# Attention value product: key tiles 12 to 15 moved from full fp32 matmuls to a three-pass split F32R product, with the operand buffers, spills and waits this needs

A Trainium2 kernel in raw Bass, reviewed for correctness before it was run.

## The reference

~~~python
import math
import jax, jax.numpy as jnp
from jax import lax
import numpy as np
D_MODEL = 1024
BATCH = 1
SEQ = 128
DEPTH = 1
DEC_BATCH = 1
DEC_SEQ = 2048
PAST_LEN = 128
GRID_W = 64
D_MIX = D_MODEL
D_ATT = D_MIX // 2
D_CONV = D_MIX - D_ATT
HEAD_DIM = 64
V_DIM = 2 * HEAD_DIM
N_ATT_HEADS = D_ATT // V_DIM
CONV_W = 3
ROPE_FREQS = HEAD_DIM // 4
ROPE_BASE = 10000.0
Q_BLOCK = 128
EPS = 1e-6
SPLITS = (D_ATT, D_ATT, D_ATT, D_ATT, D_CONV, D_CONV, D_CONV, D_CONV)
D_IN = sum(SPLITS)
kernel_name = "hymba_diffattn_shortconv_dit_step"
def _rms(x, w):
    xf = x.astype(jnp.float32)
    y = xf * lax.rsqrt(jnp.mean(xf * xf, axis=-1, keepdims=True) + EPS)
    return (y * w.astype(jnp.float32)).astype(x.dtype)
def _modulation(cvec, w_ada, b_ada):
    m = jax.nn.silu(cvec) @ w_ada + b_ada
    return jnp.split(m, 3, axis=-1)
def _lambda_init(layer):
    return 0.8 - 0.6 * math.exp(-0.3 * layer)
def _axial_rope_tables(n):
    rows = n // GRID_W
    t = jnp.arange(rows * GRID_W)
    row = (t // GRID_W).astype(jnp.float32)
    col = (t % GRID_W).astype(jnp.float32)
    inv = 1.0 / (ROPE_BASE ** (jnp.arange(ROPE_FREQS, dtype=jnp.float32) / ROPE_FREQS))
    ang_r = row[:, None] * inv
    ang_c = col[:, None] * inv
    shp = (1, n, 1, 1, ROPE_FREQS)
    return (jnp.cos(ang_r).reshape(shp), jnp.sin(ang_r).reshape(shp),
            jnp.cos(ang_c).reshape(shp), jnp.sin(ang_c).reshape(shp))
def _rope_half(x, cos, sin):
    x1, x2 = jnp.split(x, 2, axis=-1)
    cos = cos.astype(x.dtype)
    sin = sin.astype(x.dtype)
    return jnp.concatenate([x1 * cos - x2 * sin, x2 * cos + x1 * sin], axis=-1)
def _apply_axial_rope(x, tables):
    cos_r, sin_r, cos_c, sin_c = tables
    xr, xc = jnp.split(x, 2, axis=-1)
    return jnp.concatenate([_rope_half(xr, cos_r, sin_r), _rope_half(xc, cos_c, sin_c)], axis=-1)
def _diff_attention(q, k, v, lam):
    b, nq = q.shape[0], q.shape[1]
    nblk = nq // Q_BLOCK
    qb = q.reshape(b, nblk, Q_BLOCK, N_ATT_HEADS, 2, HEAD_DIM).swapaxes(0, 1)
    scale = HEAD_DIM ** -0.5
    def one(qblk):
        s = jnp.einsum('bqhmd,bkhmd->bhmqk', qblk, k).astype(jnp.float32) * scale
        p = jax.nn.softmax(s, axis=-1)
        a = p[:, :, 0] - lam * p[:, :, 1]
        return jnp.einsum('bhqk,bkhe->bqhe', a.astype(v.dtype), v)
    out = lax.map(one, qb)
    return out.swapaxes(0, 1).reshape(b, nq, N_ATT_HEADS, V_DIM)
def _short_conv(u, w, b):
    up = jnp.pad(u, ((0, 0), (1, 1), (0, 0)))
    return up[:, :-2] * w[0] + up[:, 1:-1] * w[1] + up[:, 2:] * w[2] + b
def _project(x, shift, scale, norm_w, w_in, q_norm_w, k_norm_w):
    b, n = x.shape[0], x.shape[1]
    h = _rms(x, norm_w) * (1 + scale) + shift
    z = h @ w_in
    idx = list(np.cumsum(SPLITS)[:-1])
    q, k, v, g_att, cb, cc, ch, g_conv = jnp.split(z, idx, axis=-1)
    q = _rms(q.reshape(b, n, N_ATT_HEADS, 2, HEAD_DIM), q_norm_w)
    k = _rms(k.reshape(b, n, N_ATT_HEADS, 2, HEAD_DIM), k_norm_w)
    v = v.reshape(b, n, N_ATT_HEADS, V_DIM)
    return q, k, v, g_att, cb, cc, ch, g_conv
def _finish(x, att, g_att, cb, cc, ch, g_conv, gate, subln_w, conv_w, conv_b, w_out, lam_init):
    b, n = x.shape[0], x.shape[1]
    att = _rms(att, subln_w) * (1.0 - lam_init)
    att = att.reshape(b, n, D_ATT) * jax.nn.silu(g_att)
    conv = cb * _short_conv(cc * ch, conv_w, conv_b) * jax.nn.silu(g_conv)
    y = jnp.concatenate([att, conv], axis=-1) @ w_out
    return x + gate * y
def setup_inputs(seed: int = 0) -> dict:
    key = jax.random.key(seed)
    ks = jax.random.split(key, 20)
    f = jnp.float32
    nrm = lambda k, s, sc: jax.random.normal(k, s, f) * sc
    return {
        "x_prompt": nrm(ks[0], (BATCH, SEQ, D_MODEL), 1.0),
        "x_sample": nrm(ks[1], (DEC_BATCH, DEC_SEQ, D_MODEL), 1.0),
        "cache_k": nrm(ks[2], (DEC_BATCH, DEPTH, PAST_LEN, N_ATT_HEADS, 2, HEAD_DIM), 1.0),
        "cache_v": nrm(ks[3], (DEC_BATCH, DEPTH, PAST_LEN, N_ATT_HEADS, V_DIM), 1.0),
        "c": nrm(ks[4], (DEC_BATCH, D_MODEL), 1.0),
        "c_ctx": nrm(ks[5], (D_MODEL,), 1.0),
        "norm_w": 1.0 + nrm(ks[6], (DEPTH, D_MODEL), 0.02),
        "w_ada": nrm(ks[7], (DEPTH, D_MODEL, 3 * D_MODEL), 0.5 * D_MODEL ** -0.5),
        "b_ada": nrm(ks[8], (DEPTH, 3 * D_MODEL), 0.02),
        "w_in": nrm(ks[9], (DEPTH, D_MODEL, D_IN), D_MODEL ** -0.5),
        "q_norm_w": 1.0 + nrm(ks[10], (DEPTH, HEAD_DIM), 0.02),
        "k_norm_w": 1.0 + nrm(ks[11], (DEPTH, HEAD_DIM), 0.02),
        "lambda_q1": nrm(ks[12], (DEPTH, HEAD_DIM), 0.1),
        "lambda_k1": nrm(ks[13], (DEPTH, HEAD_DIM), 0.1),
        "lambda_q2": nrm(ks[14], (DEPTH, HEAD_DIM), 0.1),
        "lambda_k2": nrm(ks[15], (DEPTH, HEAD_DIM), 0.1),
        "subln_w": 1.0 + nrm(ks[16], (DEPTH, V_DIM), 0.02),
        "conv_w": nrm(ks[17], (DEPTH, CONV_W, D_CONV), CONV_W ** -0.5),
        "conv_b": nrm(ks[18], (DEPTH, D_CONV), 0.02),
        "w_out": nrm(ks[19], (DEPTH, D_MIX, D_MODEL), D_MIX ** -0.5),
    }
def reference(x_prompt, x_sample, cache_k, cache_v, c, c_ctx, norm_w, w_ada, b_ada, w_in,
              q_norm_w, k_norm_w, lambda_q1, lambda_k1, lambda_q2, lambda_k2, subln_w,
              conv_w, conv_b, w_out):
    rope = _axial_rope_tables(x_sample.shape[1])
    xp = x_prompt
    xs = x_sample
    new_k = []
    new_v = []
    for i in range(DEPTH):
        lam_init = _lambda_init(i)
        lam = (jnp.exp(jnp.sum(lambda_q1[i].astype(jnp.float32) * lambda_k1[i].astype(jnp.float32)))
               - jnp.exp(jnp.sum(lambda_q2[i].astype(jnp.float32) * lambda_k2[i].astype(jnp.float32)))
               + lam_init)
        sh_c, sc_c, ga_c = _modulation(c_ctx, w_ada[i], b_ada[i])
        q, k, v, g_att, cb, cc, ch, g_conv = _project(xp, sh_c, sc_c, norm_w[i], w_in[i],
                                                      q_norm_w[i], k_norm_w[i])
        new_k.append(k)
        new_v.append(v)
        att = _diff_attention(q, k, v, lam)
        xp = _finish(xp, att, g_att, cb, cc, ch, g_conv, ga_c, subln_w[i], conv_w[i], conv_b[i],
                     w_out[i], lam_init)
        sh, sc, ga = _modulation(c, w_ada[i], b_ada[i])
        q, k, v, g_att, cb, cc, ch, g_conv = _project(xs, sh[:, None], sc[:, None], norm_w[i],
                                                      w_in[i], q_norm_w[i], k_norm_w[i])
        q = _apply_axial_rope(q, rope)
        k = _apply_axial_rope(k, rope)
        k_all = jnp.concatenate([k, cache_k[:, i].astype(k.dtype)], axis=1)
        v_all = jnp.concatenate([v, cache_v[:, i].astype(v.dtype)], axis=1)
        att = _diff_attention(q, k_all, v_all, lam)
        xs = _finish(xs, att, g_att, cb, cc, ch, g_conv, ga[:, None], subln_w[i], conv_w[i],
                     conv_b[i], w_out[i], lam_init)
    new_cache_k = jnp.stack(new_k, axis=1)
    new_cache_v = jnp.stack(new_v, axis=1)
    return (xp, xs, new_cache_k, new_cache_v)
_drawn_inputs = setup_inputs
def setup_inputs(seed=0):
    import zlib
    import numpy as np
    out = dict(_drawn_inputs(seed))
    spreads = {}
    factors = {'cache_k': 8.0,
     'cache_v': 8.0,
     'norm_w': 2.843,
     'q_norm_w': 8.0,
     'k_norm_w': 2.739,
     'lambda_q1': 8.0,
     'lambda_k1': 4.597,
     'lambda_q2': 64.0,
     'lambda_k2': 8.0,
     'subln_w': 64.0,
     'conv_b': 26.682}
    for name, (base, spread) in spreads.items():
        noise = np.random.default_rng([zlib.crc32(name.encode()), seed]).standard_normal(out[name].shape)
        drawn = base * np.exp(spread * noise) if base else spread * noise
        out[name] = __import__('jax').numpy.asarray(drawn.astype(out[name].dtype))
    for name, factor in factors.items():
        out[name] = (out[name] * factor).astype(out[name].dtype)
    return out
~~~

## The kernel before

This version passed the check below.

Parts that the change does not touch are left out, as marked.

~~~python
import math
from contextlib import ExitStack
import numpy as np
import concourse.bass as bass
from concourse import mybir
F32 = mybir.dt.float32
F32R = mybir.dt.float32r
ALU = mybir.AluOpType
ACT = mybir.ActivationFunctionType
AX = mybir.AxisListType
P = 128
D = 1024
DJ = D // P
SAMPLE, PROMPT, CACHE = 2048, 128, 128
T = SAMPLE + PROMPT
KEYS = SAMPLE + CACHE
KCOLS = KEYS + PROMPT
H = 4
HD = 64
N = 512
NG = -(-T // N)
GW = -(-T // (NG * 64)) * 64
GROUPS = [(g * GW, min(GW, T - g * GW)) for g in range(NG)]
TG = NG - 1
SPLIT = SAMPLE - GROUPS[TG][0]
XG = 256
XGROUPS = [(g * XG, XG) for g in range(SAMPLE // XG)] + [(SAMPLE, PROMPT)]
XN = len(XGROUPS)
ADA = [(0, 4), (4, 8), (8, 12), (12, 14), (14, 16)]
KT = KEYS // P
TILES = T // P
EPS = 1e-6
LAM_INIT = 0.8 - 0.6 * math.exp(-0.3 * 0)
BANKS = 5
QK_UNITS = 2 * NG
CV = 5
CV_UNITS = CV * NG
QT = SAMPLE // P
NORM_AT = {2: 0, 4: 1, 5: 2, 6: 3}
ITS = H * QT // 4
TGROUPS = [(0, 4), (4, 4), (8, 4), (12, 4), (16, 1)]
PIECES = [(0, 1024), (1024, 1792), (1792, KEYS)]
WIDE = [512, 384, 384]
PARTS = [(1, 1024, 1408), (1, 1408, 1792), (2, 1792, KEYS)]
S_COMB, S_TR, S_PV, S_OUT = 1, 2, 4, 5
GATE_ROWS = [(v, o) for v in range(2) for o in range(-1, DJ)]
GATE_CUT = [0, 6, 12, 18, 18]
NT = H * QT
WO0 = 5
def wait(eng, sem, value):
    if isinstance(value, int) and value <= 0:
        return
    eng.wait_ge(sem, value)
def hymba_layer(nc, a):
    spill = {}
    for name, shape in (("k", [H, 2, P, KCOLS]), ("q", [H, 2, P, T]), ("v", [H, P, TILES, P]),
                        ("ga", [H, P, T]), ("cv", [H, 2, P, T]), ("att", [H, P, T])):
        spill[name] = nc.dram_tensor(f"spill_{name}", shape, F32, kind="Internal").ap()
    ctx = ExitStack()
    with ctx:
        def sb(name, shape, dt=F32, c=ctx):
            return c.enter_context(nc.sbuf_tensor(name, shape, dt))
        def sem(name):
            return ctx.enter_context(nc.semaphore(name))
        ps = ctx.enter_context(nc.psum_tensor("ps", [P, 8, N], F32))
        cst = sb("cst", [P, 3, P])
        ident, ones, blk = cst[:, 0], cst[:, 1], cst[:, 2]
        small = sb("small", [P, 67])
        norm_w, qk_w, subln = small[:, 0:8], small[:, 8:10], small[:, 10:11]
# ... lines 70 to 79 left out
        lamc = sb("lamc", [P, 2])
        sublns = sb("sublns", [P, 1])
        qks = sb("qks", [P, 2])
        tick = sb("tick", [P, 1])
        stt = sb("stt", [P, 2, 8, 6])
        with ExitStack() as ectx:
            sc = sb("sc", [P, DJ, 32], F32, ectx)
            lamv = sb("lamv", [P, 4, HD], F32, ectx)
            lamj = sb("lamj", [P, 2, HD], F32, ectx)
        with ExitStack() as ectx:
            qsl = sb("qsl", [P, 2, GW], F32R, ectx)
            blkr = sb("blkr", [P, P], F32R, ectx)
        cb = sb("cb", [P, D])
        cw = sb("cw", [P, 4])
        with ExitStack() as actx:
            with ExitStack() as mctx:
                wad = sb("wad", [P, 16, DJ, P], F32, mctx)
                raw2 = sb("raw2", [P, 2, DJ, P], F32, mctx)
                modr = sb("modr", [P, 16 * P], F32, mctx)
                craw = sb("craw", [P, H * P], F32, mctx)
            hT = sb("hT", [P, 2, DJ, T], F32R, actx)
            with ExitStack() as qctx:
                sb("pad2", [P, 2, 2, DJ, P], F32, qctx)
                qx = sb("qx", [P, 8, N], F32, qctx)
                xt1 = sb("xt1", [P, 2, D], F32, qctx)
# ... lines 105 to 118 left out
            ep = sb("ep", [P, 2 * H * P], F32, uctx)
            stp = sb("stp", [P, 4, 2 * H], F32, uctx)
            sb("upad3", [P, 2 * T - 2 * H * P - 8 * H + 2 * P], F32, uctx)
            vp = sb("vp", [P, H, P], F32, uctx)
        with ExitStack() as bctx:
            kb = sb("kb", [P, 2, 2, KEYS], F32R, bctx)
            qb = sb("qb", [P, 4, 2, 2, P], F32R, bctx)
            sb("epad", [P, P], F32, bctx)
            e1 = sb("e1", [P, 2, KEYS], F32, bctx)
            e0 = sb("e0", [P, 4, KEYS], F32, bctx)
            with ExitStack() as kctx:
                kp = sb("kp", [P, H, T], F32R, kctx)
            at = sb("at", [P, 2, KT, 2 * P], F32, bctx)
            vb = sb("vb", [P, KT, P], F32, bctx)
            atto = sb("atto", [P, 2, 2 * P], F32, bctx)
            sb("spad", [P, 12 * 8 + 8 * H], F32, bctx)
            worw = sb("worw", [P, 2, DJ, P], F32, bctx)
            with ExitStack() as pctx:
                sb("vpad", [P, 6 * H * P], F32, pctx)
                sb("qpad", [P, 9 * H * P - P], F32, pctx)
                qp = sb("qp", [P, 2, 2 * H, P], F32R, pctx)
            wo = sb("wo", [P, DJ, 2, DJ, P], F32R, bctx)
        with ExitStack() as cctx:
            atr = sb("atr", [P, H, N], F32, cctx)
            csr = sb("csr", [P, 4, N], F32, cctx)
            sb("pad0", [P, 2 * KEYS - 8 * N], F32, cctx)
            mixc0 = sb("mixc0", [P, 2, H, N], F32R, cctx)
            gar = sb("gar", [P, H, N], F32, cctx)
            sb("pad1", [P, 2 * KEYS + 17 * P - 12 * N], F32, cctx)
            cy = sb("cy", [P, 2, N], F32, cctx)
            with ExitStack() as rctx:
                cr2a = sb("cr2a", [P, 2, N], F32, rctx)
            csh = sb("csh", [P, 2, N], F32R, cctx)
            sb("pad2a", [P, KEYS - 4 * N], F32, cctx)
            yo = sb("yo", [P, 4, N], F32, cctx)
# ... lines 154 to 272 left out
        den_done = sem("den_done")
        rden_done = sem("rden_done")
        rl_done = sem("rl_done")
        coef_done = sem("coef_done")
        e1_done = sem("e1_done")
        e1a_done = sem("e1a_done")
        e0_done = sem("e0_done")
        a_ready = sem("a_ready")
        a1_ready = sem("a1_ready")
        t_mm = sem("t_mm")
        t_act = sem("t_act")
        t_dve = sem("t_dve")
        pv_mm = sem("pv_mm")
        att_evac = sem("att_evac")
        att_stored = [sem(f"att_stored{i}") for i in range(2)]
        c_raw = [sem(f"c_raw{i}") for i in range(2)]
        c_whi = sem("c_whi")
        c_wlo = sem("c_wlo")
        c_at = sem("c_at")
        c_ga = sem("c_ga")
        c_mix = [sem(f"c_mix{i}") for i in range(2)]
        c_x = [sem(f"c_x{i}") for i in range(2)]
        c_sq = sem("c_sq")
        c_sqh = sem("c_sqh")
        c_sql = sem("c_sql")
# ... lines 298 to 312 left out
        V_UNITS = TILES
        QK0 = V_UNITS
        CV0 = V_UNITS + H * QK_UNITS
        ALL = CV0 + H * CV_UNITS
        CHUNKS = 32
        QKC, CVC = 4, 12
        CV_SLOT = [4, 1, 0, 2, 3]
        CV_RAW = [0, 1, 0, 1, 0]
# ... lines 321 to 324 left out
        def v_tiles(g):
            return range(max(0, 2 * g - 3), 2 * g - 1) if g < XN else range(2 * g - 3, TILES)
        def trbank(g):
            cnt = TGROUPS[g][1]
            return ps[:, 5 + g % 2, 0:cnt * P] if g < 4 else ps[:, 4, 3 * P:(3 + cnt) * P]
# ... lines 330 to 340 left out
        def _(sp):
# ... lines 342 to 372 left out
            for hl, src in ((0, vhi), (1, vlo)):
                sp.dma_start(spill["k"][:, hl, :, T:KCOLS].rearrange("h p t -> p h t"),
                             src.rearrange("p (h t) -> p h t", h=H)).then_inc(stored, 16)
            sp.wait_ge(mod_cp, len(ADA))
            sp.wait_ge(mod_tr, len(ADA))
            sp.wait_ge(w_lo, 4)
            for g in range(1, XN + 1):
# ... lines 380 to 385 left out
                if 2 <= g <= 3:
                    load_w(g + 2, g % 2)
                if g == 8:
                    sp.wait_ge(w_lo, 5)
                    load_w(6, 0)
                if g == XN:
                    sp.wait_ge(hlo_ready, XN)
                    sp.dma_start(scr[:, 0:2 * T], a["rope"]).then_inc(s_rope, 16)
                for t in v_tiles(g):
                    sp.wait_ge(z_used, t + 1)
                    sp.dma_start(spill["v"][:, :, t, :].rearrange("h p e -> p h e"),
                                 vout[t % 2].rearrange("p (h e) -> p h e", h=H)).then_inc(v_stored[t % 2], 16)
            sp.dma_start(a["new_v"], vout[(TILES - 1) % 2]).then_inc(aux_stored, 16)
            for h in range(H):
                for u in range(QK_UNITS):
                    c0, n = GROUPS[u % NG]
                    if u == 2:
                        sp.wait_ge(w_lo, 6 + 2 * h)
                        load_w(7 + 2 * h, 1)
                    if u == (7 if h < H - 1 else 5):
                        sp.wait_ge(w_lo, 7 + 2 * h)
                        load_w(8 + 2 * h, 0)
                    if h == H - 1 and u == 6:
                        sp.wait_ge(w_lo, CVC + 2)
                        load_w(CVC + 3, 1)
# ... lines 411 to 418 left out
                    for hl, src in ((0, qhi), (1, qlo)):
                        sp.dma_start(dst[h, hl, :, c0:c0 + n], src[u % 2][:, 0:n]).then_inc(q_stored[u % 2], 16)
            def load_q(t, head, col):
                for ver in range(2):
                    for hl in range(2):
                        half = HD * (hl ^ ver)
                        sp.dma_start(f32(qb[half:half + HD, t, ver]),
                                     spill["q"][head, hl, :, col:col + P].rearrange("(m d) t -> d m t", m=2))\
                            .then_inc(s_q[t], 16)
            def load_k(head):
                for hl in range(2):
                    for k0, k1, c0 in ((0, SAMPLE, 0), (SAMPLE, KEYS, T)):
                        sp.dma_start(f32(kb[HD * hl:HD * hl + HD, head % 2, :, k0:k1]),
                                     spill["k"][head, hl, :, c0:c0 + k1 - k0].rearrange("(m d) t -> d m t", m=2))\
                            .then_inc(s_k, 16)
            def load_v(head, part):
                j0, j1 = (0, 9) if part == 0 else (9, KT - 1)
                sp.dma_start(vb[:, j0:j1], spill["v"][head, :, j0:j1]).then_inc(s_v[part], 16)
                if part == 1:
                    sp.dma_start(vb[:, KT - 1], a["cache_v"][:, head * P:(head + 1) * P]).then_inc(s_v[part], 16)
            def load_prompt():
                for head in range(H):
                    for hl in range(2):
                        for ver in range(2):
                            half = HD * (hl ^ ver)
                            sp.dma_start(f32(qp[half:half + HD, ver, 2 * head:2 * head + 2]),
                                         spill["q"][head, hl, :, SAMPLE:T].rearrange("(m d) t -> d m t", m=2))\
                                .then_inc(s_p, 16)
                        sp.dma_start(f32(kp[HD * hl:HD * hl + HD, head, 0:2 * P].rearrange("p (m t) -> p m t", m=2)),
                                     spill["k"][head, hl, :, SAMPLE:T].rearrange("(m d) t -> d m t", m=2))\
                            .then_inc(s_p, 16)
            def load_prompt_v():
                sp.dma_start(vp[:], spill["v"][:, :, TILES - 1].rearrange("h p e -> p h e")).then_inc(s_vp, 16)
            def load_gate(i):
                f = next(f for f in range(H) if i < GATE_CUT[f + 1])
# ... lines 454 to 458 left out
                src = a["c_rows"][:, v] if o < 0 else a["w_gate"][o]
                sp.dma_start(raw[:, i % 2].rearrange("p j t -> p (j t)"), src).then_inc(s_gate[i % 2], 16)
            def store_conv(f, tg):
                c0, c1 = behind(tg)
                sp.wait_ge(cvc, 4 + 6 * (NG * f + tg) + 6)
                for hl, src in ((0, chi), (1, clo)):
                    sp.dma_start(spill["cv"][f, hl, :, c0:c1], src[:, 0:c1 - c0]).then_inc(stored, 16)
            def first_keys(k0, k1, c0, done):
                for hl in range(2):
                    sp.dma_start(f32(kb[HD * hl:HD * hl + HD, 0, :, k0:k1]),
                                 spill["k"][0, hl, :, c0:c0 + k1 - k0].rearrange("(m d) t -> d m t", m=2)).then_inc(done, 16)
            for f in range(H):
                c = CVC + CV * f
                for tg in range(NG):
# ... lines 473 to 479 left out
                    if tg < 3:
                        for i in range(GATE_CUT[f] + 2 * tg, min(GATE_CUT[f] + 2 * tg + 2, GATE_CUT[f + 1])):
                            load_gate(i)
                    sp.wait_ge(z_used, CV0 + CV_UNITS * f + CV * tg + 1)
                    sp.dma_start(spill["ga"][f, :, c0:c0 + n], gs[:, 0:n]).then_inc(aux_stored, 16)
                    if tg == 3 and f + 1 < H:
                        sp.wait_ge(g_done, GATE_CUT[f + 1])
# ... lines 487 to 525 left out
            def load_att(tg):
# ... lines 527 to 530 left out
                if tg == TG:
                    sp.wait_ge(p_stored, 16)
                sp.dma_start(atr[:, :, 0:n], spill["att"][:, :, c0:c0 + n].rearrange("h p t -> p h t")).then_inc(c_at, 16)
            def load_gates(tg):
                c0, n = GROUPS[tg]
                sp.dma_start(gar[:, :, 0:n], spill["ga"][:, :, c0:c0 + n].rearrange("h p t -> p h t")).then_inc(c_ga, 16)
            def load_mix(tg):
                c0, n = GROUPS[tg]
                par = tg % 2
                wait(sp, o_mm, DJ * (tg - 1))
                for hl in range(2):
                    sp.dma_start(f32(mixc[par][:, hl, :, 0:n]),
                                 spill["cv"][:, hl, :, c0:c0 + n].rearrange("f p t -> p f t")).then_inc(c_mix[par], 16)
            def load_x(tg):
                c0, n = GROUPS[tg]
# ... lines 546 to 548 left out
            for it in range(ITS):
                head = it // 4
                for t in range(4):
# ... lines 552 to 557 left out
                    if it % 4 == 0 and head > 0 and t == 2:
                        sp.wait_ge(pv_mm, 4 * it - 1)
                        load_v(head, 0)
                    if it % 4 == 0 and head > 0 and t == 3:
                        sp.wait_ge(pv_mm, 4 * it)
                        load_v(head, 1)
                    if it + 1 < ITS:
# ... lines 565 to 574 left out
            load_gates(1)
            sp.wait_ge(pv_mm, NT)
            sp.wait_ge(c_wlo, DJ)
            sp.wait_ge(p_stored, 16)
# ... lines 579 to 586 left out
                    load_x(tg + 1)
                c0, n = GROUPS[tg]
                for o in range(DJ):
                    sp.wait_ge(o_used, DJ * tg + o + 1)
                    sp.dma_start(a["y"][o, :, c0:c0 + n], yo[:, o % 4, 0:n]).then_inc(o_st[o % 4], 16)
            for i in range(4):
                sp.wait_ge(o_st[i], 16 * 2 * NG)
        @block.gpsimd
        def _(pool):
            pool.memset(sc[:], 0.0).then_inc(sc_zero, 1)
            pool.memset(eps[:], EPS).then_inc(zr_ready, 1)
            pool.memset(lamc[:, 0:1], 1.0).then_inc(p_t1, 1)
            pool.wait_ge(s_rope, 16)
            def qk_unit(h, u, unit=True, lo=True):
                k = QK_UNITS * h + u
                b = u % 2
                if unit:
                    n = GROUPS[u % NG][1]
                    t1, t2 = qt1[b][:, 0:n], qt2[b][:, 0:n]
                    cols = slice(GROUPS[u % NG][0], GROUPS[u % NG][0] + n)
                    if u == NG + 1:
                        pool.wait_ge(aux_stored, 16 * (h + 2))
                    pool.wait_ge(z_used, QK0 + k + 1)
                    wait(pool, q_hi, k - 1)
                    wait(pool, q_lo, k - 1)
                    pool.tensor_tensor(t1, qzn[b][:, 0:n], cosT[:, cols], ALU.mult).then_inc(p_t1, 1)
                    pool.wait_ge(sh_ready, k + 1)
                    pool.tensor_tensor(t2, t2, sinT[:, cols], ALU.mult).then_inc(p_t2, 1)
                    pool.wait_ge(p_t1, 1 + k + 1)
                    pool.wait_ge(p_t2, k + 1)
                    pool.tensor_tensor(t1, t1, t2, ALU.add).then_inc(zr_ready, 1)
                if lo:
                    n = GROUPS[(u - 1) % NG][1]
                    pool.wait_ge(q_hi, k)
                    if u > 2 or not isinstance(h, int) or h > 0:
                        pool.wait_ge(q_stored[1 - b], 32 * (5 * h + (u - 3) // 2 + 1))
                    pool.tensor_tensor(r32(qlo[1 - b][:, 0:n]), qt1[1 - b][:, 0:n], qhi[1 - b][:, 0:n], ALU.subtract)\
                        .then_inc(q_lo, 1)
# ... lines 625 to 634 left out
            def factors(n, t):
                b = t % 2
                pool.wait_ge(rden_done, n + 1)
                pool.tensor_tensor(stt[:, b, 6, 2:4], stt[:, b, 6, 0:2], lamc[:, :], ALU.mult).then_inc(rl_done, 1)
                pool.wait_ge(rl_done, n + 1)
                pool.tensor_tensor(three(stt[:, b, 7, :]), three(stt[:, b, 3, :]), bc(stt[:, b, 6, 2:4]), ALU.mult)\
                    .then_inc(coef_done, 1)
                pool.wait_ge(coef_done, n + 1)
                for c, k0, k1 in PARTS:
                    pool.tensor_tensor(e1[:, b, k0:k1], e1[:, b, k0:k1],
# ... lines 645 to 649 left out
                for i, (k0, k1) in enumerate(((1024, 1600), (1600, KEYS))):
                    pool.wait_ge(e1_done, 3 * n + 2 + i)
                    pool.wait_ge(e0_done, 3 * n + 2 + i)
                    add = pool.tensor_tensor(e0[:, t, k0:k1], e0[:, t, k0:k1], e1[:, b, k0:k1], ALU.add)
                add.then_inc(a1_ready, 1)
# ... lines 655 to 660 left out
        def _(pe):
            def spread(g):
# ... lines 663 to 668 left out
                for i in range(XGROUPS[g][1] // P):
                    mm = pe.matmul(ps[:, 5 + g % 2, i * P:(i + 1) * P], ones, dg[:, g % 2, i], start=True, stop=True)
                mm.then_inc(sum_mm, 1)
            def passes(out, slot_of, rhs_of, parts=None, ready=0, factors=None):
                todo = [(0, 0), (0, 1), (1, 0)]
# ... lines 674 to 754 left out
            def prompt_product():
                pe.wait_ge(pr_a, 2)
                pe.wait_ge(s_vp, 16)
                for h in range(H):
                    mm = pe.matmul(ps[:, 7, h * P:(h + 1) * P], vp[:, h], atp[:, h], start=True, stop=True)
                mm.then_inc(pr_mm, 1)
            def conv_unit(f, tg, s):
                c0, n = GROUPS[tg]
                if tg == 0:
                    pe.wait_ge(w_lo, CVC + CV * f + s + 1)
                pe.wait_ge(z_used, CV0 + CV_UNITS * f + CV * tg + s - 4)
                passes(ps[:, (CV0 + s) % BANKS, 0:n], lambda l, j: w[:, CV_SLOT[s], l, j, :],
                       lambda r, j: hT[:, r, j, c0:c0 + n])
# ... lines 768 to 790 left out
            def early_thirds(m):
# ... lines 792 to 794 left out
                else:
                    pe.wait_ge(z_used, ALL - 2)
                for ver in range(2):
                    mm = pe.matmul(early_third(m), qb[:, 0, ver, m], kb[:, 1, m, 0:WIDE[2]], start=(ver == 0), stop=(ver == 1))
                mm.then_inc(s_ctx, 1)
            for i in range(CV_UNITS):
                conv_unit(H - 1, i // CV, i % CV)
# ... lines 802 to 813 left out
            def transposes(n, t, g):
# ... lines 815 to 817 left out
                if g == 0:
                    pe.wait_ge(a_ready, n + 1)
                if g == 2:
                    pe.wait_ge(a1_ready, n + 1)
                if g == 1:
                    wait(pe, t_dve, n)
                else:
                    wait(pe, t_act, {0: 4 * n - 1, 2: 4 * n + 1, 3: 4 * n + 2, 4: 4 * n}[g])
                for i in range(cnt):
                    mm = pe.transpose(trbank(g)[:, i * P:(i + 1) * P], e0[:, t, (j0 + i) * P:(j0 + i + 1) * P], ident)
                mm.then_inc(t_mm, 1)
            def product(b, half, part):
                js = (range(0, 9), range(9, KT))[half]
                cut = (0, 2, 4, 6, 9) if half == 0 else (0, 2, 4, 6, 8)
                for i in range(cut[part], cut[part + 1]):
                    mm = pe.matmul(ps[:, 7, b * 2 * P:(b + 1) * 2 * P], vb[:, js[i]], at[:, b, js[i], :],
                                   start=(half == 0 and i == 0), stop=(half == 1 and i == len(js) - 1))
                if part == 3:
                    mm.then_inc(pv_mm, 1)
            def step(it, t, sc=True, tr=True, tr_last=True, pv=True):
                n = 4 * it + t
                for p in range(4):
                    if sc:
                        if p == 0:
                            pe.wait_ge(s_q[t], 64 * (it + 1))
                            if t == 0:
                                pe.wait_ge(s_k, 64 + 64 * (it // 4))
                        if not (isinstance(n, int) and n == 1 and p < 2):
                            pe.wait_ge(exp_done, 4 * n + p - 1)
# ... lines 847 to 849 left out
                            pe.wait_ge(s_k, 64)
                        wait(pe, expc_done, 2 * n)
                        wait(pe, t_act, 4 * (n - S_TR))
                        scores(it, t, ps[:, 4, 0:WIDE[2]], 0, 2).then_inc(s_ctx, 1)
                    if p == 0 and tr_last:
                        if sc or n == NT:
                            pe.wait_ge(expc_done, 2 * n)
                        transposes(n - 1 - S_TR, (t - 1 - S_TR) % 4, 4)
                    if pv:
                        half = t % 2
                        b = t // 2
                        if p == 0:
                            pe.wait_ge(s_v[half], (32 if half else 16) * ((it + 3) // 4))
                            if half == 0:
                                pe.wait_ge(t_act, 4 * (n - 3) + 3)
                                wait(pe, att_evac, 2 * it - (2 if t == 0 else 1))
                            else:
                                pe.wait_ge(t_act, 4 * (n - 3))
                                pe.wait_ge(t_dve, n - 3)
                        product(b, half, p)
                    if tr:
                        transposes(n - S_TR, (t - S_TR) % 4, p)
                    if sc and p == 2:
                        pe.wait_ge(expc_done, 2 * n + 1)
                        scores(it, t, ps[:, 4, 0:WIDE[2]], 1, 2).then_inc(s_ctx, 1)
            pe.wait_ge(z_used, ALL)
            for it in range(2):
                for t in range(0 if it else 1, 4):
                    n = 4 * it + t
                    if n == S_PV:
                        pe.wait_ge(pr_a, 3)
# ... lines 881 to 884 left out
            def csums(k, n):
# ... lines 886 to 894 left out
                else:
                    bank = 6 + k % 2
                    if k == H:
                        pe.wait_ge(t_dve, NT)
                    elif k == H + 1:
                        pe.wait_ge(att_evac, NT // 2)
# ... lines 901 to 904 left out
                else:
                    pe.matmul(ps[:, bank, 0:n], onesr[:], csh[:, k % 2, 0:n], start=True, stop=False)
                    pe.matmul(ps[:, bank, 0:n], onesr[:], csl[:, k % 2, 0:n], start=False, stop=True).then_inc(c_sum, 1)
            def out_half(tg, o, half):
                n = GROUPS[tg][1]
                k = DJ * tg + o
# ... lines 911 to 927 left out
                if half:
                    mm.then_inc(o_mm, 1)
            step(ITS, 0, sc=False)
            for h in range(H):
# ... lines 932 to 946 left out
        def _(act):
            act.wait_ge(s_const, 48)
            act.wait_ge(sc_zero, 1)
            act.activation(sc[:, :, 0:2], c_in.rearrange("p (j v) -> p j v", v=2), ACT.Silu).then_inc(sc_ready, 1)
            act.wait_ge(lam_ch, 2)
            act.activation(lamt[:, 2:4], lamt[:, 0:2], ACT.Exp).then_inc(lam_e, 1)
            def w_split(c, buf, slot, ordinal):
                act.wait_ge(s_raw[buf], 16 * ordinal)
                act.activation(w[:, slot, 0], raw[:, buf], ACT.Copy).then_inc(w_hi, 1)
            def v_hi(t):
                act.wait_ge(z_mm, t + 1)
                if t < 2:
                    act.wait_ge(stored, 32)
                else:
                    act.wait_ge(v_stored[t % 2], 16 * (t // 2))
                act.activation(vout[t % 2], ps[:, t % BANKS, :], ACT.Copy).then_inc(z_used, 1)
            def x_square(g):
                if g == 0:
                    act.wait_ge(s_x[0], 16)
                    act.activation(xt[0], xbuf(0).rearrange("p j t -> p (j t)").rearrange("p (i d) -> p i d", i=2),
                                   ACT.Square).then_inc(sq_ready, 1)
                    return
                act.wait_ge(s_xt[g % 2], 16 * ((g + 1) // 2))
                for i in range(XGROUPS[g][1] // P):
                    sq = act.activation(xt[g % 2][:, i], xt[g % 2][:, i], ACT.Square, accum_out=xss[:, g, i:i + 1])
                sq.then_inc(sq_ready, 1)
            def mod_copy(i):
                n0, n1 = ADA[i]
# ... lines 975 to 1265 left out
        def _(dve):
# ... lines 1267 to 1287 left out
            fold()
            def w_split(c, buf, slot, src=raw):
                dve.wait_ge(w_hi, c + 1)
                dve.tensor_tensor(w[:, slot, 1], src[:, buf], f32(w[:, slot, 0]), ALU.subtract).then_inc(w_lo, 1)
            def x_recip(g):
                dve.wait_ge(std_ready, g + 1)
# ... lines 1294 to 1315 left out
            for c in range(2):
                w_split(c, c, c)
            dve.wait_ge(mod_tr, len(ADA))
            dve.tensor_tensor(mod[:, 0:16], ps[:, 7, 0:32].rearrange("p (n v) -> p n v", v=2),
                              b_ada[:, 0:16].rearrange("p (n o) -> p n o", o=1).to_broadcast([P, 16, 2]), ALU.add)\
# ... lines 1321 to 1344 left out
                    .then_inc(hlo_ready, 1)
                if g == 0:
                    cache_lo(0)
                if g < 2:
                    x_recip(g + 1)
                if g + 1 < XN:
                    normalize(g + 1)
                if 1 <= g < XN - 2:
                    x_recip(g + 2)
                if g == 6:
                    w_split(4, 0, 4)
            dve.wait_ge(lam_ch, 7)
            dve.tensor_copy(blkr[:], blk).then_inc(blk_ready, 1)
            def square_lo(k, u):
                n = GROUPS[u % NG][1]
                dve.wait_ge(sq_hi, k + 1)
                dve.wait_ge(sq_all, k + 1)
                wait(dve, sum_mm, XN + k - 1)
                dve.tensor_tensor(qsl[:, u % 2, 0:n], qsq[:, 0:n], f32(qsh[:, u % 2, 0:n]), ALU.subtract)\
                    .then_inc(sq_lo, 1)
            def qk_unit(h, u, ahead=True):
                n = GROUPS[u % NG][1]
                comp = 1 - u // NG
                k = QK_UNITS * h + u
                b = u % 2
# ... lines 1370 to 1373 left out
                half = ps[:, 5 + (XN + u) % 2, 0:n]
                dve.scalar_tensor_tensor(half, half, HD * EPS, qr2[b][:, 0:n], ALU.add, ALU.mult).then_inc(half_vr2, 1)
                dve.wait_ge(half_vr2, k + 1)
                dve.scalar_tensor_tensor(rs, half, -1.5, rs, ALU.add, ALU.mult).then_inc(rstd_ready, 1)
                dve.wait_ge(rstd_ready, XN + k + 1)
                wait(dve, p_t1, k)
                wait(dve, sh_ready, k - 1)
                dve.scalar_tensor_tensor(zn, ps[:, (QK0 + u) % BANKS, 0:n], qks[:, comp:comp + 1], rs,
                                         ALU.mult, ALU.mult).then_inc(z_used, 1)
                wait(dve, zr_ready, k)
                dve.wait_ge(z_used, QK0 + k + 1)
                dve.tensor_copy(tick[:], eps[:])
                dve.stream_shuffle(qt2[b][:, 0:n], zn, [i ^ 16 for i in range(32)]).then_inc(sh_ready, 1)
# ... lines 1387 to 1495 left out
            def both_maxima(n, b):
                dve.wait_ge(mxc_done, 2 * n + 2)
                dve.wait_ge(mx_done, 4 * n + 4)
                dve.tensor_reduce(stt[:, b, 5, 2:4], stt[:, b, 0, :].rearrange("p (m c) -> p m c", m=2), AX.X,
                                  ALU.min).then_inc(gm_done, 1)
            def conv(f, last):
                dve.wait_ge(cvc, 4 + 6 * NG * f)
                dve.tensor_copy(cw[:, 0:4], taps[:, bass.ds(4 * f, 4)]).then_inc(tapped, 1)
                for s in [] if isinstance(f, int) and f == 0 else range(2, CV):
                    w_split(CVC + CV * f + s, CV_RAW[s], CV_SLOT[s])
                for tg in range(NG):
# ... lines 1507 to 1510 left out
                    dve.wait_ge(aux_stored, 16 * (1 + H) + 16 * (NG * f + tg))
                    dve.tensor_tensor(gs[:, 0:n], z[0], sig[:, 0, 0:n], ALU.mult).then_inc(z_used, 1)
                    if last and tg == TG - 1:
                        prompt_max()
                        prompt_shift()
                    dve.wait_ge(sig_ready, 2 * (NG * f + tg) + 2)
                    g = gcb[:, c0:c0 + n]
                    dve.tensor_tensor(g, z[1], sig[:, 1, 0:n], ALU.mult).then_inc(z_used, 1)
                    if last and tg == TG:
                        early_max(0)
                    dve.wait_ge(z_mm, z0 + 3)
                    dve.wait_ge(z_used, z0 + 2)
                    dve.tensor_tensor(g, z[2], g, ALU.mult).then_inc(z_used, 1)
                    if last and tg == TG - 1:
                        prompt_den()
# ... lines 1526 to 1533 left out
                    dve.wait_ge(z_mm, z0 + 4)
                    dve.tensor_copy(ccs[:, 0:n], z[3]).then_inc(z_used, 1)
                    if last and tg == TG:
                        early_max(2)
                    dve.wait_ge(z_mm, z0 + 5)
                    dve.wait_ge(z_used, z0 + 4)
                    for seq, o, cols in useq(tg):
                        um = dve.tensor_tensor(seq[:, o + 1:o + 1 + cols.stop - cols.start], z[4][:, cols], ccs[:, cols],
                                               ALU.mult)
                    um.then_inc(z_used, 1)
                    if last and tg == TG:
                        early_max(3)
                        early_max_third(1)
                        both_maxima(0, 0)
                    if tg == TG and not last:
                        w_split(CVC + CV * f + CV + 1, 1, CV_SLOT[1])
                    dve.wait_ge(z_used, z0 + 5)
                    if tg == 0:
                        dve.wait_ge(tapped, f + 1)
# ... lines 1553 to 1559 left out
                                          b_ada[:, 16:24].rearrange("p (n o) -> p n o", o=1).to_broadcast([P, DJ, 2]),
                                          ALU.add).then_inc(mod_ch, 1)
            for f in range(H):
                conv(f, f == H - 1)
            dve.wait_ge(mod_ch, 4)
            def wo_lo(n):
                dve.wait_ge(c_whi, n + 1)
                dve.tensor_tensor(wo[:, n, 1], worw[:, n % 2], f32(wo[:, n, 0]), ALU.subtract).then_inc(c_wlo, 1)
            def tr_dve(n, t):
                j0, cnt = TGROUPS[3]
                dve.wait_ge(t_mm, 5 * n + 4)
                if t % 2 == 0:
                    wait(dve, pv_mm, n - 2)
                dve.tensor_copy(at[:, t // 2, j0:j0 + cnt, (t % 2) * P:(t % 2 + 1) * P],
                                trbank(3).rearrange("p (j q) -> p j q", j=cnt)).then_inc(t_dve, 1)
            def combine(n, t):
                k0, k1 = PIECES[0]
                dve.wait_ge(e1a_done, n + 1)
                dve.scalar_tensor_tensor(e0[:, t, k0:k1], e0[:, t, k0:k1], stt[:, t % 2, 7, 0:1],
                                         e1[:, t % 2, k0:k1], ALU.mult, ALU.add).then_inc(a_ready, 1)
            def bc(x):
                return x.rearrange("p (m o) -> p m o", o=1).to_broadcast([P, 2, 3])
            def three(x):
                return x.rearrange("p (m c) -> p m c", m=2)
            def max_third(n, t, m):
                dve.wait_ge(s_ctx, 2 * n + 1 + m)
                dve.tensor_reduce(stt[:, t % 2, 0, 3 * m + 2:3 * m + 3], ps[:, 4, 0:WIDE[2]], AX.X, ALU.max,
# ... lines 1587 to 1639 left out
            def newton(tg, h):
# ... lines 1641 to 1643 left out
                dve.wait_ge(c_r2, k + 1)
                dve.scalar_tensor_tensor(half, half, P * EPS, cr2(k)[:, 0:n], ALU.add, ALU.mult).then_inc(c_half, 1)
                dve.wait_ge(c_half, k + 1)
                dve.scalar_tensor_tensor(rs, half, -1.5, rs, ALU.add, ALU.mult).then_inc(c_rs, 1)
# ... lines 1648 to 1731 left out
def kernel(**inputs):
# ... lines 1733 to 1746 left out
    small = np.concatenate([
        cols(x["norm_w"][0]), np.tile(x["q_norm_w"][0], 2)[:, None], np.tile(x["k_norm_w"][0], 2)[:, None],
# ... lines 1749 to 1771 left out
    aps = {k[3:]: nc.dram_tensor(k, v.shape, mybir.dt.from_np(v.dtype), kind="ExternalInput").ap()
           for k, v in arrays.items()}
    for name, shape in (("y", [DJ, P, T]), ("new_k", [H, P, PROMPT]), ("new_v", [P, H * P])):
        aps[name] = nc.dram_tensor(f"out_{name}", shape, F32, kind="ExternalOutput").ap()
# ... lines 1776 to 1783 left out
~~~

## The change

The value product of the attention ran all 17 key tiles as fp32 matmuls. This version runs key tiles 12 to 15 as three F32R passes, high by high, high by low and low by high, which is cheaper on TensorE at nearly fp32 accuracy. GpSimd splits those V tiles while they are produced and they are spilled per head. VectorE, which already evacuates that transpose group, writes the high part in place and the low part to a new single buffer. The tiles are regrouped between the two halves of a pair's product so that the low buffer is released early.

~~~diff
--- before.py
+++ after.py
@@ -38,8 +38,11 @@
 QT = SAMPLE // P
 NORM_AT = {2: 0, 4: 1, 5: 2, 6: 3}
 ITS = H * QT // 4
 TGROUPS = [(0, 4), (4, 4), (8, 4), (12, 4), (16, 1)]
+SB0, SB = TGROUPS[3]
+HALVES = ([0, 1, 2, 3, 12, 4, 13, 14, 15], [5, 6, 7, 8, 9, 10, 11, 16])
+CUTS = ((0, 2, 4, 6, 9), (0, 2, 4, 6, 8))
 PIECES = [(0, 1024), (1024, 1792), (1792, KEYS)]
 WIDE = [512, 384, 384]
 PARTS = [(1, 1024, 1408), (1, 1408, 1792), (2, 1792, KEYS)]
 S_COMB, S_TR, S_PV, S_OUT = 1, 2, 4, 5
@@ -53,9 +56,9 @@
     eng.wait_ge(sem, value)
 def hymba_layer(nc, a):
     spill = {}
     for name, shape in (("k", [H, 2, P, KCOLS]), ("q", [H, 2, P, T]), ("v", [H, P, TILES, P]),
-                        ("ga", [H, P, T]), ("cv", [H, 2, P, T]), ("att", [H, P, T])):
+                        ("vs", [2, H, P, SB, P]), ("ga", [H, P, T]), ("cv", [H, 2, P, T]), ("att", [H, P, T])):
         spill[name] = nc.dram_tensor(f"spill_{name}", shape, F32, kind="Internal").ap()
     ctx = ExitStack()
     with ctx:
         def sb(name, shape, dt=F32, c=ctx):
@@ -88,8 +91,10 @@
             lamj = sb("lamj", [P, 2, HD], F32, ectx)
         with ExitStack() as ectx:
             qsl = sb("qsl", [P, 2, GW], F32R, ectx)
             blkr = sb("blkr", [P, P], F32R, ectx)
+        with ExitStack() as vctx:
+            vhl = sb("vhl", [P, 2, SB, P], F32R, vctx)
         cb = sb("cb", [P, D])
         cw = sb("cw", [P, 4])
         with ExitStack() as actx:
             with ExitStack() as mctx:
@@ -127,8 +132,10 @@
             e1 = sb("e1", [P, 2, KEYS], F32, bctx)
             e0 = sb("e0", [P, 4, KEYS], F32, bctx)
             with ExitStack() as kctx:
                 kp = sb("kp", [P, H, T], F32R, kctx)
+            with ExitStack() as hctx:
+                ath = sb("ath", [P, 2, KT, 2 * P], F32R, hctx)
             at = sb("at", [P, 2, KT, 2 * P], F32, bctx)
             vb = sb("vb", [P, KT, P], F32, bctx)
             atto = sb("atto", [P, 2, 2 * P], F32, bctx)
             sb("spad", [P, 12 * 8 + 8 * H], F32, bctx)
@@ -137,8 +144,9 @@
                 sb("vpad", [P, 6 * H * P], F32, pctx)
                 sb("qpad", [P, 9 * H * P - P], F32, pctx)
                 qp = sb("qp", [P, 2, 2 * H, P], F32R, pctx)
             wo = sb("wo", [P, DJ, 2, DJ, P], F32R, bctx)
+            atl = sb("atl", [P, SB, 2 * P], F32R, bctx)
         with ExitStack() as cctx:
             atr = sb("atr", [P, H, N], F32, cctx)
             csr = sb("csr", [P, 4, N], F32, cctx)
             sb("pad0", [P, 2 * KEYS - 8 * N], F32, cctx)
@@ -281,8 +289,12 @@
         a1_ready = sem("a1_ready")
         t_mm = sem("t_mm")
         t_act = sem("t_act")
         t_dve = sem("t_dve")
+        t_dvh = sem("t_dvh")
+        vs_hi = sem("vs_hi")
+        vs_lo = sem("vs_lo")
+        vs_stored = sem("vs_stored")
         pv_mm = sem("pv_mm")
         att_evac = sem("att_evac")
         att_stored = [sem(f"att_stored{i}") for i in range(2)]
         c_raw = [sem(f"c_raw{i}") for i in range(2)]
@@ -394,8 +406,13 @@
                 for t in v_tiles(g):
                     sp.wait_ge(z_used, t + 1)
                     sp.dma_start(spill["v"][:, :, t, :].rearrange("h p e -> p h e"),
                                  vout[t % 2].rearrange("p (h e) -> p h e", h=H)).then_inc(v_stored[t % 2], 16)
+                    if SB0 <= t < SB0 + SB:
+                        sp.wait_ge(vs_lo, t - SB0 + 1)
+                        for hl in range(2):
+                            sp.dma_start(spill["vs"][hl, :, :, t - SB0].rearrange("h p e -> p h e"), f32(vhl[:, hl]))\
+                                .then_inc(vs_stored, 16)
             sp.dma_start(a["new_v"], vout[(TILES - 1) % 2]).then_inc(aux_stored, 16)
             for h in range(H):
                 for u in range(QK_UNITS):
                     c0, n = GROUPS[u % NG]
@@ -431,12 +448,15 @@
                         sp.dma_start(f32(kb[HD * hl:HD * hl + HD, head % 2, :, k0:k1]),
                                      spill["k"][head, hl, :, c0:c0 + k1 - k0].rearrange("(m d) t -> d m t", m=2))\
                             .then_inc(s_k, 16)
             def load_v(head, part):
-                j0, j1 = (0, 9) if part == 0 else (9, KT - 1)
-                sp.dma_start(vb[:, j0:j1], spill["v"][head, :, j0:j1]).then_inc(s_v[part], 16)
-                if part == 1:
-                    sp.dma_start(vb[:, KT - 1], a["cache_v"][:, head * P:(head + 1) * P]).then_inc(s_v[part], 16)
+                if part == 0:
+                    sp.dma_start(vb[:, 0:5], spill["v"][head, :, 0:5]).then_inc(s_v[0], 16)
+                    for hl in range(2):
+                        sp.dma_start(f32(vhl[:, hl]), spill["vs"][hl, head]).then_inc(s_v[0], 16)
+                else:
+                    sp.dma_start(vb[:, 5:SB0], spill["v"][head, :, 5:SB0]).then_inc(s_v[1], 16)
+                    sp.dma_start(vb[:, KT - 1], a["cache_v"][:, head * P:(head + 1) * P]).then_inc(s_v[1], 16)
             def load_prompt():
                 for head in range(H):
                     for hl in range(2):
                         for ver in range(2):
@@ -595,8 +615,15 @@
         def _(pool):
             pool.memset(sc[:], 0.0).then_inc(sc_zero, 1)
             pool.memset(eps[:], EPS).then_inc(zr_ready, 1)
             pool.memset(lamc[:, 0:1], 1.0).then_inc(p_t1, 1)
+            for t in range(SB0, SB0 + SB):
+                rows = vout[t % 2].rearrange("p (j e) -> p j e", j=SB)
+                pool.wait_ge(z_used, t + 1)
+                wait(pool, vs_stored, 32 * (t - SB0))
+                pool.tensor_copy(vhl[:, 0], rows).then_inc(vs_hi, 1)
+                pool.wait_ge(vs_hi, t - SB0 + 1)
+                pool.tensor_tensor(vhl[:, 1], rows, f32(vhl[:, 0]), ALU.subtract).then_inc(vs_lo, 1)
             pool.wait_ge(s_rope, 16)
             def qk_unit(h, u, unit=True, lo=True):
                 k = QK_UNITS * h + u
                 b = u % 2
@@ -826,13 +853,18 @@
                 for i in range(cnt):
                     mm = pe.transpose(trbank(g)[:, i * P:(i + 1) * P], e0[:, t, (j0 + i) * P:(j0 + i + 1) * P], ident)
                 mm.then_inc(t_mm, 1)
             def product(b, half, part):
-                js = (range(0, 9), range(9, KT))[half]
-                cut = (0, 2, 4, 6, 9) if half == 0 else (0, 2, 4, 6, 8)
+                js, cut = HALVES[half], CUTS[half]
+                out = ps[:, 7, b * 2 * P:(b + 1) * 2 * P]
                 for i in range(cut[part], cut[part + 1]):
-                    mm = pe.matmul(ps[:, 7, b * 2 * P:(b + 1) * 2 * P], vb[:, js[i]], at[:, b, js[i], :],
-                                   start=(half == 0 and i == 0), stop=(half == 1 and i == len(js) - 1))
+                    j, first, last = js[i], half == 0 and i == 0, half == 1 and i == len(js) - 1
+                    if SB0 <= j < SB0 + SB:
+                        pe.matmul(out, vhl[:, 0, j - SB0], ath[:, b, j], start=first, stop=False)
+                        pe.matmul(out, vhl[:, 0, j - SB0], atl[:, j - SB0], start=False, stop=False)
+                        mm = pe.matmul(out, vhl[:, 1, j - SB0], ath[:, b, j], start=False, stop=last)
+                    else:
+                        mm = pe.matmul(out, vb[:, j], at[:, b, j, :], start=first, stop=last)
                 if part == 3:
                     mm.then_inc(pv_mm, 1)
             def step(it, t, sc=True, tr=True, tr_last=True, pv=True):
                 n = 4 * it + t
@@ -858,15 +890,16 @@
                     if pv:
                         half = t % 2
                         b = t // 2
                         if p == 0:
-                            pe.wait_ge(s_v[half], (32 if half else 16) * ((it + 3) // 4))
+                            pe.wait_ge(s_v[half], (32 if half else 48) * ((it + 3) // 4))
                             if half == 0:
                                 pe.wait_ge(t_act, 4 * (n - 3) + 3)
                                 wait(pe, att_evac, 2 * it - (2 if t == 0 else 1))
                             else:
                                 pe.wait_ge(t_act, 4 * (n - 3))
-                                pe.wait_ge(t_dve, n - 3)
+                        if p == 2 and half == 0:
+                            pe.wait_ge(t_dve, n - 2)
                         product(b, half, p)
                     if tr:
                         transposes(n - S_TR, (t - S_TR) % 4, p)
                     if sc and p == 2:
@@ -958,8 +991,10 @@
                 if t < 2:
                     act.wait_ge(stored, 32)
                 else:
                     act.wait_ge(v_stored[t % 2], 16 * (t // 2))
+                if SB0 <= t - 2 < SB0 + SB:
+                    act.wait_ge(vs_lo, t - 2 - SB0 + 1)
                 act.activation(vout[t % 2], ps[:, t % BANKS, :], ACT.Copy).then_inc(z_used, 1)
             def x_square(g):
                 if g == 0:
                     act.wait_ge(s_x[0], 16)
@@ -1353,8 +1388,9 @@
                     x_recip(g + 2)
                 if g == 6:
                     w_split(4, 0, 4)
             dve.wait_ge(lam_ch, 7)
+            dve.wait_ge(vs_stored, 32 * SB)
             dve.tensor_copy(blkr[:], blk).then_inc(blk_ready, 1)
             def square_lo(k, u):
                 n = GROUPS[u % NG][1]
                 dve.wait_ge(sq_hi, k + 1)
@@ -1568,11 +1604,14 @@
             def tr_dve(n, t):
                 j0, cnt = TGROUPS[3]
                 dve.wait_ge(t_mm, 5 * n + 4)
                 if t % 2 == 0:
-                    wait(dve, pv_mm, n - 2)
-                dve.tensor_copy(at[:, t // 2, j0:j0 + cnt, (t % 2) * P:(t % 2 + 1) * P],
-                                trbank(3).rearrange("p (j q) -> p j q", j=cnt)).then_inc(t_dve, 1)
+                    wait(dve, pv_mm, n - 1)
+                cols = slice((t % 2) * P, (t % 2 + 1) * P)
+                src = trbank(3).rearrange("p (j q) -> p j q", j=cnt)
+                dve.tensor_copy(ath[:, t // 2, j0:j0 + cnt, cols], src).then_inc(t_dvh, 1)
+                dve.wait_ge(t_dvh, n + 1)
+                dve.tensor_tensor(atl[:, :, cols], src, f32(ath[:, t // 2, j0:j0 + cnt, cols]), ALU.subtract).then_inc(t_dve, 1)
             def combine(n, t):
                 k0, k1 = PIECES[0]
                 dve.wait_ge(e1a_done, n + 1)
                 dve.scalar_tensor_tensor(e0[:, t, k0:k1], e0[:, t, k0:k1], stt[:, t % 2, 7, 0:1],
~~~

## The check

The check is the build for the chip, then a run in the instruction-level simulator with its race detector on. The run must end, and the outputs must be finite and agree with the reference within bounds. The ways it can end:

A. it passes
B. a data race: two accesses to the same memory (SBUF, PSUM or DRAM) that nothing orders, a PSUM bank conflict among them
C. a semaphore race: a wait that different increments can meet, or an increment or clear that is not ordered with a wait and can change what the wait sees
D. deadlock or hang: instructions wait on each other for ever, whether the build finds the cycle, the simulator stops, or the run times out
E. NaN or inf turns up in an output or on the way
F. wrong values: finite, but they differ from the reference by more than the check allows
G. a read of memory that was never written or still holds another tile's data, or an access out of bounds
H. the build refuses the kernel: no space, an operand or instruction that the hardware rules do not allow, or a check of the builder such as low-precision accumulation
I. the chip stops the program with an error

## The review, before the run

**`atl`, one buffer for all pairs.** PE reads it in half 0 only, in parts 2 and 3, since `HALVES[0]` is `[0, 1, 2, 3, 12, 4, 13, 14, 15]`. Step n ends with `pv_mm` = n-3. The pair before even tile m is (m-2, m-1), and its half 0 runs at step m+2, so `pv_mm` = m-1. `wait(dve, pv_mm, n - 1)` is exactly that. Odd tiles follow in DVE order.

That product precedes the group-3 transposes of tile m on PE, so the wait closes no cycle. The older `ath` use needs only m-3.

**Read after write.** At half-0 step n the pair is (n-4, n-3). `pe.wait_ge(t_dve, n - 2)` stands before part 2, the first to use tile 12. `t_dve` is raised by the second DVE operation, which itself waits on `t_dvh`, so it covers `ath` and `atl`. Group-1 transposes at p=1 already ask for n-2. Tail step 66 asks for 64, the total.

**PSUM.** Bank 6 is read twice by DVE. PE returns to it through `wait(pe, t_dve, n)`, raised after both reads. In bank 7 only tile 0 starts a group and only tile 16 stops it, and the pairs stay sequential. Only one input of the subtraction is in PSUM.

**Tiles 5 to 8 move to half 1.** The half-1 wait `t_act >= 4*(n-3)` covers all four ACT evacuations of each tile of the pair. For the overwrite, ACT's own `pv_mm` wait is not shown. Transposes of tile m start at step m+2, after half 1 of the old pair at step m+1, so PE order and `t_mm` still separate them.

**`vhl` sharing.** It is 1024 floats: exactly `qsl` (896) plus `blkr` (128), and exactly `cb`.
- Against `sc`, `lamv` and `lamj`: Pool waits for `z_used` 13, far behind modulation and the `lam_ch` 2 that ACT awaited.
- Against `qsl` and `blkr`: DVE is their only writer shown and waits `vs_stored, 32 * SB` = 128, which is 4 tiles × 2 DMAs × 16.
- Against `cb`: it appears to hold the gate row, and SP waits `g_done` 18 at f=2. The first V load targets `vb`, which lies on the end of `hT`, so it comes in the last conv at the earliest.

**V spill chain.** Pool waits `vs_stored` 32·(t-12) before rewriting, and at that moment no later store has been issued, so no partial count can satisfy it. ACT rewrites `vout` only after `vs_lo` t-13: 1, 2, 3 for t = 14, 15, 16. SP stores tiles 12 at g=7, 13 and 14 at g=8, and 15 at g=9. Following ACT, Pool and SP around gives no cycle.

`spill["vs"]` is written as [hl, h, p, tile, e] and read per head as [p, tile, e]. The write's use of the SB axis for heads works because both are 4.

**`load_v`.** Part 0 has three DMAs, 48; part 1 has two, 32; the PE waits match. Reloads wait for `pv_mm` 4·it-1 and 4·it, the last half 0 and half 1 of the old head. Tiles 0–4, 5–11 and 16 in `vb` plus 12–15 in `vhl` cover every key.

**Numerics and dtypes.** Both F32R operands are written through F32R outputs or copied back as bytes already rounded. The dropped low-by-low term is negligible. Mixed fp32 and F32R passes all accumulate in fp32 PSUM.

**Least trusted: the placement of `atl`.** It follows `wo`, at floats 53888 to 54912 of the overlay. The full total is about 56,500 floats plus small tensors, against 57,344 in 224 KiB (SBUF page of the Trainium skill). That fits if the unseen tensors and the reserved space, the DMA-descriptor scratch among it, together stay under about 850.

DVE first writes `atl` for tile 0. If a conv staging buffer of the earlier overlay reaches that far, its last store is not visibly ordered with the write. The author sized and guarded every other overlay, and the single buffering suggests that free space was counted.

Chances: A 0.66, B 0.15, C 0.02, D 0.04, E 0.01, F 0.04, G 0.02, H 0.05, I 0.01.

Forecast: A

## The result

The version passed the check. It also gave the right result on a Trainium2 chip.

## An earlier try

An earlier version of this change read memory that it had not written, or went out of bounds:

~~~text
RuntimeError: Attempt to read data for sbuf tensor hT (id: 33) accessed memory that's potentially conflicting with
  - kb (line 65, 
~~~

From that version to this one:

~~~diff
--- before.py
+++ after.py
@@ -858,80 +858,18 @@
                 out = ps[:, 7, b * 2 * P:(b + 1) * 2 * P]
                 for i in range(cut[part], cut[part + 1]):
                     j, first, last = js[i], half == 0 and i == 0, half == 1 and i == len(js) - 1
                     if SB0 <= j < SB0 + SB:
                         pe.matmul(out, vhl[:, 0, j - SB0], ath[:, b, j], start=first, stop=False)
                         pe.matmul(out, vhl[:, 0, j - SB0], atl[:, j - SB0], start=False, stop=False)
                         mm = pe.matmul(out, vhl[:, 1, j - SB0], ath[:, b, j], start=False, stop=last)
                     else:
                         mm = pe.matmul(out, vb[:, j], at[:, b, j, :], start=first, stop=last)
-                if part == 3:
-                    mm.then_inc(pv_mm, 1)
-            def scores(it, t, out, m, c):
-                k0, k1 = PIECES[c]
-                for ver in range(2):
-                    for c0 in range(k0, k1, WIDE[c]):
-                        c1 = c0 + WIDE[c]
-                        keys = kb[:, 0, m, c0:c1] if isinstance(it, int) else \
-                            kb[:, bass.ds((it // 4) % 2, 1), m, c0:c1].rearrange("p o t -> p (o t)")
-                        mm = pe.matmul(out[:, c0 - k0:c1 - k0], qb[:, t, ver, m], keys, start=(ver == 0), stop=(ver == 1))
-                return mm
-            def early_scores(p):
-                if p == 0:
-                    pe.wait_ge(s_q[0], 64)
-                    pe.wait_ge(s_k0, 32 * (NG - 1))
-                    pe.wait_ge(pr_v, 2)
-                wait(pe, exp_done, p)
-                scores(0, 0, early_pair(p % 2), p // 2, p % 2).then_inc(s_pair, 1)
-            def early_thirds(m):
-                if m == 0:
-                    pe.wait_ge(s_k1, 64)
-                    pe.wait_ge(pr_a, 3)
-                else:
-                    pe.wait_ge(z_used, ALL - 2)
-                for ver in range(2):
-                    mm = pe.matmul(early_third(m), qb[:, 0, ver, m], kb[:, 1, m, 0:WIDE[2]], start=(ver == 0), stop=(ver == 1))
-                mm.then_inc(s_ctx, 1)
-            for i in range(CV_UNITS):
-                conv_unit(H - 1, i // CV, i % CV)
-                if i == CV * (TG - 1):
-                    prompt_scores()
-                if i == CV * (TG - 1) + 3:
-                    prompt_transposes()
-                if i == CV * (TG - 1) + 4:
-                    prompt_product()
-                if i > CV * TG:
-                    early_scores(i - CV * TG - 1)
-                if i == CV * TG + 2:
-                    early_thirds(0)
-                if i == CV * TG + 4:
-                    early_thirds(1)
-            def transposes(n, t, g):
-                j0, cnt = TGROUPS[g]
-                if isinstance(n, int) and n == 0 and g == 0:
-                    pe.wait_ge(pr_v, 2)
-                if g == 0:
-                    pe.wait_ge(a_ready, n + 1)
-                if g == 2:
-                    pe.wait_ge(a1_ready, n + 1)
-                if g == 1:
-                    wait(pe, t_dve, n)
-                else:
-                    wait(pe, t_act, {0: 4 * n - 1, 2: 4 * n + 1, 3: 4 * n + 2, 4: 4 * n}[g])
-                for i in range(cnt):
-                    mm = pe.transpose(trbank(g)[:, i * P:(i + 1) * P], e0[:, t, (j0 + i) * P:(j0 + i + 1) * P], ident)
-                mm.then_inc(t_mm, 1)
-            def product(b, half, part):
-                js = (range(0, 9), range(9, KT))[half]
-                cut = (0, 2, 4, 6, 9) if half == 0 else (0, 2, 4, 6, 8)
-                for i in range(cut[part], cut[part + 1]):
-                    mm = pe.matmul(ps[:, 7, b * 2 * P:(b + 1) * 2 * P], vb[:, js[i]], at[:, b, js[i], :],
-                                   start=(half == 0 and i == 0), stop=(half == 1 and i == len(js) - 1))
                 if part == 3:
                     mm.then_inc(pv_mm, 1)
             def step(it, t, sc=True, tr=True, tr_last=True, pv=True):
                 n = 4 * it + t
                 for p in range(4):
                     if sc:
                         if p == 0:
                             pe.wait_ge(s_q[t], 64 * (it + 1))
                             if t == 0:
~~~

## Which parts matter

Each of these was run through the same check:

- the change without its part at lines 435 to 834 (from `j0, j1 = (0, 9) if part == 0 else (9, KT - 1)`) of the kernel before: deadlocked ("DeadlockException: Deadlock detected! / simulate(): machine quiescent with 7 timeline(s) still parked — deadlock: /   core 0 I-1065: parked on SemWait { wait: SyncWait { sync_type: semaphore, id: 125, ant_name: Some("s_rope"), wait_mode: sem_ge_imm, wait_value: Some(16), wait_reg: None }, receive_overhead_ns: 8 }")
- the change without its part at lines 962 to 1574 (from `act.activation(vout[t % 2], ps[:, t % BANKS, :], ACT.Copy).then_inc(z_`) of the kernel before: failed with a data race ("RaceCondition: Single-core race (core 0) / WRITE(scr) without proper synchronization with prior op READ(scr) which is Pool instruction #10, but this WRITE is only synchronized with Pool instructions through #6. / Prior Instruction I-1075 :  PL TensorTensor wait:S[vs_hi]>=1 out=[dt.float32r@vhl_set+512:[[1024, 128], [1, 512]]] in=[dt.float32@scr_set+6656:[[8000, 128], [1, 512]], dt.float32@vhl_set:[[1024, 128], [1, 512]]] op=AluOpType.subtract  update:S[vs_lo]++1")

## Why

**V rows in `vout`.** Pool now reads each row buffer twice, at `pool.tensor_copy(vhl[:, 0], rows)` and at the `tensor_tensor` after it. ACT reuses a buffer two tiles later. Before the change, from t = 2 on, ACT's only printed wait for the buffer's readers was on `v_stored`. SP issues that store before `sp.wait_ge(vs_lo, t - SB0 + 1)`, so its count says nothing about Pool's read of that tile.

The new gate is `act.wait_ge(vs_lo, t - 2 - SB0 + 1)`, which asks for 1, 2 and 3 at t = 14, 15 and 16. The run without the part from line 962 shows the need. It raced on `scr` against a Pool subtract with `wait:S[vs_hi]>=1`, a value that `t - SB0 + 1` gives only at t = 12. The message does not name the writer; the next printed writer of that buffer is ACT at t = 14. The same part also held DVE's `vs_stored` wait and the new `tr_dve`. The run stopped before judging either.

**The split chain.** SP's order is:
1. At g = 7, `v_tiles` gives tiles 11 and 12, and SP waits for `vs_lo` 1.
2. At g = 9, SP issues the `s_rope` load.

Pool's order in the changed version is the split loop, then `pool.wait_ge(s_rope, 16)`. Without the part from line 435 there is no split loop, so nothing raises `vs_lo`. SP never leaves g = 7, and the `s_rope` wait parks, as that run reports. With the loop in front, Pool feeds SP before it waits for the rope load; the `vs_stored` counts it awaits inside the loop come from stores that SP issues after earlier `vs_lo` values. Placing the loop after the `s_rope` wait would close a cycle (not run).

**`atl`, one buffer.** Step n ends with `pv_mm` = n-3. The pair before even tile m, (m-2, m-1), has its half 0 at step m+2, which ends with m-1. `wait(dve, pv_mm, n - 1)` asks for exactly that. Only half 0 reads `atl`, because `HALVES[0]` holds 12 to 15.

PE's program order already puts that product before tile m's group-3 transposes, which DVE also awaits through `t_mm`. So whether the old `n - 2` would have been reported is not settled (not run). Asking for `n` would deadlock (not run). In step m+3, PE reaches `wait(pe, t_dve, m+1)` for group 1 before part 3 raises `pv_mm` to m, while DVE's tile-m evacuation would be waiting for that m.

**Reading `ath` and `atl`.** `pe.wait_ge(t_dve, n - 2)` stands before part 2, where tile 12 is first used. `t_dve` is raised by the subtract, which follows `dve.wait_ge(t_dvh, n + 1)`, so it covers both buffers.

**V loads.** Part 0 has three DMAs and PE asks for 48 per head. Part 1 has two and PE asks for 32. Leaving 16 for part 0 would let one DMA's worth of increments release the product while V data was still in flight (not run).

**Earlier try.** Its diff shows a pasted second copy of a block after the new `product`. The copy included the `for i in range(CV_UNITS)` loop and the old `product`, which redefined the new one. The repeated `conv_unit` calls read `hT` again with old waits already met. That fits the message naming `hT` against `kb`. The diff between the two versions shows no other change.

**Not settled.** No run isolates the `atl` placement, the `vs_stored` wait before `blkr`, or the `p == 2` wait. The pass shows that this build fits and that this run raised no conflict. It does not show which unseen line separates `atl` from earlier overlays.

## On a chip

The version also gave the right result on a Trainium2 chip, which covers the F32R split and the waits for that run; other timings and any speed gain are not shown. The Trainium skill (VectorE: DVE Perf Modes; GPSIMD Engine Reference) says program order alone does not make a dependent Vector read, or a cross-core Pool read, safe on silicon. The code waits on `t_dvh` and `vs_hi` at its two new same-engine read-after-write places, though the Pool subtract reads back only partitions that the same core wrote.

## The review in hindsight

The forecast was right. Two steps decided it. The first was counting `pv_mm` to m-1 for the single `atl` buffer. The second was following the V chain: "ACT rewrites `vout` only after `vs_lo` t-13: 1, 2, 3 for t = 14, 15, 16", together with the check that ACT, Pool and SP form no cycle. The two left-out runs fail in that chain, one by deadlock and one by a race.

Two places stand out among those the review closed weakly. For the `atl` overlay, "The author sized and guarded every other overlay" is trust and not a line of code. The deciding lines are not printed, and the review did name the place as least trusted. The list of ACT gates also stops at `vs_lo` 3, so Pool's read of tile 15 is not matched there with the next writer of that `vout` slot. Neither gap turned out to hide a fault.

## What to carry to other kernels

When a second engine starts reading a staging buffer, check that the buffer's next writer is ordered after that reader as well; here the semaphore of the first reader's store did not cover it, as the race run shows. When a new wait is put into an engine's early stream, find its producer and check that the producer is not itself queued behind something the waiter issues later. After moving or replacing a helper, look for a leftover second copy: repeated emission code can read memory that an overlay has since taken.
